# A change to a kernel

A Trainium2 kernel in raw Bass. Each change is traced through the code before it is run; then its result is given, and at the end why.

## The inputs

From the reference program:

~~~python
D_MODEL = 2048
BATCH = 1
SEQ = 256
DEPTH = 2
SSM_WIDTH = D_MODEL // 2
SSM_GROUP = 16
SSM_GROUPS = SSM_WIDTH // SSM_GROUP
SSM_STATE = 64
ATTN_WIDTH = D_MODEL - SSM_WIDTH
HEAD_DIM = 64
ATTN_HEADS = ATTN_WIDTH // (2 * HEAD_DIM)
MIX_WIDTH = SSM_WIDTH + ATTN_WIDTH
IN_WIDTH = 2 * SSM_WIDTH + 4 * ATTN_WIDTH
ROPE_THETA = 10000.0
Q_BLOCK = 128
NORM_EPS = 1e-6
DT_MIN = 1e-3
DT_MAX = 1e-1
DEPTH_2 = 1
CHUNK = 64
PLE_DIM = 256
RW_HEADS = 16
RW_HEAD_DIM = 64
RW_WIDTH = RW_HEADS * RW_HEAD_DIM
RW_DECAY_LORA = 64
RW_A_LORA = 64
RW_GATE_LORA = 160
RW_GN_EPS = 64e-5
RW_COLS = 3 * RW_WIDTH + RW_DECAY_LORA + RW_A_LORA + RW_GATE_LORA
RW_SPLITS = (RW_WIDTH, 2 * RW_WIDTH, 3 * RW_WIDTH, 3 * RW_WIDTH + RW_DECAY_LORA, 3 * RW_WIDTH + RW_DECAY_LORA + RW_A_LORA)
MLA_HEADS = 8
MLA_Q_RANK = 512
MLA_KV_RANK = 512
MLA_NOPE = 128
MLA_ROPE = 64
MLA_V = 128
MLA_COLS = MLA_Q_RANK + MLA_KV_RANK + MLA_ROPE
ROPE_BASE = 10000.0
GATE_COLS = 2 * D_MODEL
D_FF = 5632
def setup_inputs(seed=0):
    out = dict(first_inputs(seed))
    for name, value in second_inputs(seed + 1).items():
        if name != "x":
            out[name + "_2"] = value
    return out
def setup_inputs(seed=0):
    import zlib
    import numpy as np
    out = dict(_drawn_inputs(seed))
    spreads = {}
    factors = {'norm_g': 6.398,
     'ssm_a_re': 64.0,
     'ssm_a_im': 58.544,
     'ssm_b_re': 64.0,
     'ssm_b_im': 64.0,
     'ssm_c_re': 64.0,
     'ssm_c_im': 64.0,
     'ssm_log_step': 64.0,
     'b_glu': 8.0,
     'lam_q1': 3.916,
     'lam_k1': 8.0,
     'lam_q2': 8.0,
     'sub_g': 8.0,
     'rw_w2_2': 28.853,
     'rw_lnx_w_2': 32.752,
     'rw_lnx_b_2': 34.368,
     'mla_q_norm_2': 8.0,
     'mla_kv_norm_2': 8.0,
     'post_mix_norm_2': 3.713,
     'pre_ffn_norm_2': 3.775,
     'conv_b_2': 3.839,
     'post_ffn_norm_2': 18.195,
     'ple_norm_2': 23.62,
     'rw_k_k_2': 3.755,
     'rw_k_a_2': 2.902,
     'rw_r_k_2': 2.995}
    for name, (base, spread) in spreads.items():
        noise = np.random.default_rng([zlib.crc32(name.encode()), seed]).standard_normal(out[name].shape)
        drawn = base * np.exp(spread * noise) if base else spread * noise
        out[name] = __import__('jax').numpy.asarray(drawn.astype(out[name].dtype))
    for name, factor in factors.items():
        out[name] = (out[name] * factor).astype(out[name].dtype)
    return out
~~~

## The kernel

This version passes the check below. Parts that the changes do not touch are left out, as marked.

~~~python
import math
from contextlib import ExitStack
import numpy as np
import concourse.bass as bass
from concourse import mybir
F32 = mybir.dt.float32
FR = mybir.dt.float32r
I32 = mybir.dt.int32
ALU = mybir.AluOpType
ACT = mybir.ActivationFunctionType
AX = mybir.AxisListType.X
MUL, ADD, SUB, MAX, MIN = ALU.mult, ALU.add, ALU.subtract, ALU.max, ALU.min
# ... lines 13 to 18 left out
PCOL = {}
NPAR = 0
for _n, _c in PARAMS:
    PCOL[_n] = NPAR
# ... lines 23 to 29 left out
CCOL = {}
NCON = 0
for _n, _c in CONSTS:
    CCOL[_n] = NCON
# ... lines 34 to 87 left out
class Cursor:
    def __init__(self, at):
        self.at = at
    def alloc(self, n):
        assert not self.at < N1 < self.at + n
        self.at += n
        assert self.at <= N1 + N2, self.at
        return self.at - n
_c = Cursor(0)
RING = _c.alloc(NR * UNIT)
X = _c.alloc(4096)
PAR = _c.alloc(NPAR)
CON = _c.alloc(NCON)
COS = _c.alloc(256)
SIN = _c.alloc(256)
MODC = _c.alloc(96)
GP = _c.alloc(16)
RS = _c.alloc(256)
RS2 = _c.alloc(256)
LAM = _c.alloc(4)
CA = _c.alloc(16)
TMP = _c.alloc(1024)
# ... lines 110 to 120 left out
_c = Cursor(N1)
# ... lines 122 to 128 left out
_c = Cursor(BASE)
AR, BK, Y, G = (_c.alloc(n) for n in (4096, 4096, 2048, 2048))
KPE, KPZ, LO, GD, GD2 = (_c.alloc(256) for _ in range(5))
PL, OMM, OKA, W0H = (_c.alloc(n) for n in (64, 27, 8, 16))
TMPS = _c.at
# ... lines 134 to 144 stand in the diff
_c = Cursor(BASE)
FO, FT, EM, PP = (_c.alloc(n) for n in (4096, 1536, 4096, 512))
# ... lines 147 to 149 left out
class Mem:
    def __init__(self, nc, ctx):
# ... lines 152 to 156 left out
        self.ps = ctx.enter_context(nc.psum_tensor("acc", [128, 8 * 512], F32))
        self.scr_u = nc.dram_tensor("scr_u", (2, 1024, 256), F32).ap()
# ... lines 159 to 171 left out
    def V(self, off, *dims, p0=0, np_=128):
        t, n, o = (self.ar, N1, off) if off < N1 else (self.up, N2, off - N1)
        return bass.AP(tensor=t, offset=p0 * n + o, ap=[[n, np_]] + self.steps(dims))
# ... lines 175 to 177 left out
    def B(self, bank, off, *dims, p0=0, np_=128):
        return bass.AP(tensor=self.ps, offset=p0 * 4096 + bank * 512 + off, ap=[[4096, np_]] + self.steps(dims))
    def par(self, name, j=0, np_=128, p0=0):
        return self.V(PAR + PCOL[name] + j, 1, np_=np_, p0=p0)
    def con(self, name, n=None, j=0, np_=128, p0=0):
        return self.V(CON + CCOL[name] + j, n or dict(CONSTS)[name], np_=np_, p0=p0)
    def mask4(self, name):
        return self.V(CON + CCOL[name], (0, 4), (1, 128))
    def HT(self, j):
        return self.R(HS + 256 * j, 256), self.R(HS + 4096 + 256 * j, 256)
    def HT4(self, g):
        return self.R(HS + 1024 * g, 1024), self.R(HS + 4096 + 1024 * g, 1024)
    def up_tile(self, at, j):
        return self.R(NF + at - N1 + 256 * j, 256)
# ... lines 192 to 225 left out
        self.o, self.name, self.l, self.n, self.bank, self.before = o, name, l, n, bank, before
        self.kind = "xf" if (name, l) == ("w_outm", 1) else kind_of(name, n)
        self.slots = {}
class Timeline:
# ... lines 230 to 234 left out
        self.bgs = []
        self.pend = []
        self.tiles = []
        self.out_of = {}
        self.marks = set()
# ... lines 240 to 260 left out
    def add(self, *beat):
        self.beats.append(beat)
# ... lines 263 to 301 left out
        before, self.bank_user[b] = self.bank_user.get(b), user
# ... lines 303 to 317 left out
    def drain(self, *gens):
        while any(g in self.bgs for g in gens):
            self.bg()
# ... lines 321 to 328 left out
                    self.give(t.slots[of][0], sem, ("ev", t.o))
# ... lines 330 to 332 left out
    def follow(self, bank=None):
# ... lines 334 to 346 left out
        for blk in range(nt * nk):
# ... lines 348 to 428 left out
        for _ in range(20):
# ... lines 430 to 439 left out
        for _ in range(10 if p else 0):
            yield
        self.add("s5_phase", l, p)
        for _ in range(4):
# ... lines 444 to 475 left out
    def final(self):
        for k in range(16):
            self.add("fin", k)
            yield
        for i in range(2):
# ... lines 481 to 504 stand in the diff
            for i, rest in enumerate((3, 1, 1, 2, 3, 2, 2, 1, 1)):
                self.add("mla", h, i)
                for _ in range(rest):
                    yield
    def rms(self, tag, total):
        self.add("rms", tag, total)
    def run(self):
# ... lines 512 to 523 left out
        for n, _ in enumerate(first):
# ... lines 525 to 543 left out
        for l in range(2):
# ... lines 545 to 576 left out
            self.mod_rest = 4
            if l:
# ... lines 579 to 591 stand in the diff
        self.bgs.append(gr)
        self.stream("w_in2", 0, 28, 28, 40, 16, per=4)
# ... lines 594 to 606 stand in the diff
        self.stream("w_brw", 0, 0, 0, 16, 8, per=1)
        self.drain(gm)
        for k in range(8):
            self.add("part", "ya", k)
# ... lines 611 to 665 left out
    def then_inc(self, sem, *keys):
        p = self.port
        p.signals.count(sem, 1, p.name, *keys)
        p.n[sem] = p.n.get(sem, 0) + 1
        p.newest, self.told = (sem, p.n[sem]), True
        if self.ins is not None:
            self.ins.then_inc(p.signals.sems[sem], 1)
# ... lines 673 to 677 left out
    def wait_ge(self, sem, key):
        if self.e is not None:
            self.wait_value(sem, self.signals.value[sem, key])
# ... lines 681 to 697 left out
    def tt(self, o, a, b, op):
        self.begin()
        return self.put(self.e and self.e.tensor_tensor(o, a, b, op))
    def ts(self, o, a, s1, s2, o1, o2=None):
        self.begin()
        if s2 is None:
            return self.put(self.e and self.e.tensor_scalar(o, a, s1, None, o1))
        return self.put(self.e and self.e.tensor_scalar(o, a, s1, s2, o1, o2))
    def stt(self, o, a, s, b, o1, o2):
        self.begin()
        return self.put(self.e and self.e.scalar_tensor_tensor(out=o, in0=a, scalar=s, in1=b, op0=o1, op1=o2))
# ... lines 709 to 711 left out
    def recip(self, o, a):
        self.begin()
        return self.put(self.e and self.e.reciprocal(o, a))
# ... lines 715 to 723 left out
    def act(self, o, a, f, bias=None, scale=1.0, accum=None):
        self.begin()
        kw = {} if accum is None else {"accum_out": accum}
        if f != ACT.Copy:
            kw["bias"] = self.m.con("zero", np_=o.ap[0][1], p0=o.offset // o.ap[0][0]) if bias is None else bias
        return self.put(self.e and self.e.activation(o, a, f, scale=scale, **kw))
    def mm(self, o, l, r, start, stop):
        return self.put(self.e and self.e.matmul(o, l, r, start=start, stop=stop, skip_group_check=True))
# ... lines 732 to 735 left out
        sem = BANK_FREE[tl.tiles[before[1]].kind] if before[0] == "ev" else "mod_dve"
        port.wait_ge(sem, before)
def tile_ready(port, slot):
    i, free = slot
# ... lines 740 to 742 left out
def moving(m, name, l, k):
# ... lines 744 to 755 left out
    if name == "w_brw":
        return m.HT(8 + k), ("yr", k)
    if name == "w_up":
        return m.HT(k), ("hf", k)
    if name == "w_pg":
# ... lines 761 to 773 stand in the diff
        return m.HT(j), QN + 256 * j, ("ya", j)
    if tag == "mx":
        return m.HT(j), mix_tile(j), ("mx", j)
    if tag == "p":
        return m.HT(j), PP + 256 * j, ("p", j)
    src, to = (UT, U8) if tag[0] == "ys" else (QT, KT)
    return (m.up_tile(to, j), m.up_tile(src, j)), src + 256 * j, (tag[0], tag[1], j)
U4 = [(hd, hf) for hd in range(2) for hf in range(2)]
def tensor_program(pe, m, tl, D):
    V, R, B, con = m.V, m.R, m.B, m.con
    def mm(t, k, p, b8):
        if k == 0:
            bank_ready(pe, tl, t.before)
        (r1, r2), key = moving(m, t.name, t.l, k)
        pe.wait_ge("rhs", key)
        pe.wait_ge("w_hi", p)
        M = 32 if (t.name, t.n) == ("w_in2", 26) else 128
        off = p % NS * 2 * HALF + b8 * 128
        o = B(t.bank, 0, 256, np_=M)
        pe.mm(o, R(off, M), r1, k == 0, False)
        pe.mm(o, R(off, M), r2, False, False)
        pe.wait_ge("w_lo", p)
        x = pe.mm(o, R(off + HALF, M), r1, False, k == t.nk - 1)
        told = [("out", t.o)] * (k == t.nk - 1) + [("half", p)] * (b8 == 7)
        if told:
            x.then_inc("mm", *told)
    def ev(t, ph):
# ... lines 801 to 842 left out
        for i, at in enumerate((RS, RS2)):
# ... lines 844 to 930 left out
    def rw(i, s, slot):
        Rf, Kf, Vf = AR + 512 * i + 256, BK + 512 * i + 256, Y + 256 * i
# ... lines 933 to 935 left out
        def four(bank, l, r, n=128):
# ... lines 937 to 943 left out
        if s == 0:
            pe.wait_ge("l_lw", i)
            pe.wait_ge("rw_act", "lora")
            if i:
# ... lines 948 to 966 stand in the diff
            for u, (hd, hf) in enumerate(U4):
                x = pe.mm(B(5 + hd, 256 * hf, 256), half(Af, hd, hf, 128), half(Bf, hd, hf, (256, 2), (1, 128)), True, True)
            x.then_inc("rw_pe", ("ba", i))
            if i:
                pe.wait_ge("rw_act", ("y", i - 1))
            else:
                bank_ready(pe, tl, tl.bank7)
            for hf in range(2):
                pe.tr(B(7, 128 * hf, 128), V(Af + 128 * hf, 128))
            for hf in range(2):
# ... lines 977 to 1039 left out
    def rw_seq(c):
        for hd in range(2):
            p = dict(p0=64 * hd, np_=64)
            pe.wait_ge("rw_dve", ("st", c - 1))
            for i in range(8):
                x = pe.mm(B(3 + hd, 64 * i, 64, **p), V(BK + 512 * i + 64 * c, 64, **p), V(ST_ + 64 * i, 64, **p), True, True)
            x.then_inc("rw_pe", ("tf", c, hd))
# ... lines 1047 to 1071 stand in the diff
            pe.wait_ge("ev_act", ("ev", tl.out_of["q_up", 0, h].o))
# ... lines 1073 to 1079 stand in the diff
                nk = 128 * (qb + 1)
                pe.mm(B(3, 128 * qb, nk), V(QN + 256 * h + 128 * qb, 128), V(KN + 256 * h, nk), True, False)
                x = pe.mm(B(3, 128 * qb, nk), V(QP + 256 * (h // 2) + 128 * qb, 128), V(kp, nk), False, True)
            x.then_inc("mla_pe", ("s", h))
        if i == 5:
            pe.wait_ge("mla_dve", ("w", h))
# ... lines 1086 to 1089 left out
            x.then_inc("mla_pe", ("t", h))
        if i == 7:
            pe.wait_ge("mla_act", ("pt", h))
            pe.wait_ge("ev_act2", ("ev", tl.out_of["kv_up", 0, 8 + h].o))
            v0, v1 = V(VV2 + 128 * h, 128), V(VV2 + 1024 + 128 * h, 128)
            pe.mm(B(5, 0, 128), v0, V(MPT, 128), True, True)
# ... lines 1096 to 1105 stand in the diff
    u, h = tl.part[p]
    return u, ring_at(tl, u) + h * HALF
def scalar_program(act, m, tl, D):
    V, R, B, con, par = m.V, m.R, m.B, m.con, m.par
# ... lines 1110 to 1119 left out
    def hi(p):
        u, src = half_at(tl, p)
# ... lines 1122 to 1132 left out
    def sq(tag, k):
# ... lines 1134 to 1137 left out
        act.act(V(RS, 256), B(3, 0, 256), ACT.Sqrt, bias=con("eps"), scale=1.0 / 2048).then_inc("norm_act", ("sqrt", tag))
    def rms2():
        act.wait_ge("norm_pe", "h2")
        act.act(V(RSH, 256), B(3, 0, 256), ACT.Sqrt, bias=V(LAM, 1), scale=1.0 / 2048)
        act.act(V(RS, 256), B(3, 256, 256), ACT.Sqrt, bias=con("eps"), scale=1.0 / 2048).then_inc("norm_act", ("sqrt", "h2"))
# ... lines 1143 to 1152 left out
    def sqf(g):
# ... lines 1154 to 1156 left out
        act.act(V(RS, 256), B(3, 0, 256), ACT.Sqrt, bias=con("eps"), scale=1.0 / 2048).then_inc("norm_act", ("sqrt", "hf"))
# ... lines 1158 to 1170 left out
        act.act(V(SIN, 256), V(SIN, 256), ACT.Sin).then_inc("table_act", which)
    def part(tag, j):
# ... lines 1173 to 1179 stand in the diff
        elif tag == "yr":
            act.wait_ge("rw_dve", ("yo", 3))
        elif tag == "mx":
# ... lines 1183 to 1190 left out
    def s5_setup(l, i):
# ... lines 1192 to 1198 left out
        if i in (4, 5):
            act.wait_ge("s5_dve", ("p", l, i - 4))
            at = (P1, P2)[i - 4]
# ... lines 1202 to 1217 left out
        both = lambda at: V(at, (CT1 - ARE, 2), (1, 128))
        act.wait_ge("s5_dve", ("ph", l, p))
        act.act(both(ARE), both(ARE), ACT.Sin, bias=con("hpi"), scale=-1.0)
# ... lines 1221 to 1223 left out
        for at, pe_key, to, src, key in ((1, "x", XT, 0, "xt"), (5, "y", YT, 128, "yt"), (7, "yu", U8 + 128 * b, 0, "y")):
# ... lines 1225 to 1232 left out
    def att(l, h, i):
# ... lines 1234 to 1254 left out
        if i == 12:
            act.wait_ge("att_pool", ("rs", l, h))
            for qb in range(2):
                x = act.act(V(APR + 128 * qb, 128), B(5, 128 * qb, 128), ACT.Copy, scale=V(ASS + 2 + qb, 1))
            x.then_inc("att_act", ("yn", l, h))
    def rw_first():
        act.wait_ge("ev_dve", ("ev", tl.out_of["w_in2", 0, 26].o))
# ... lines 1262 to 1280 stand in the diff
            act.act(V(BT, (128, 2), (64, 2), (1, 64)), B(7, 256, (64, 2), (128, 2), (1, 64)), ACT.Copy).then_inc("rw_act", ("bt", i))
        if s == 5:
            act.wait_ge("rw_pe", ("tkv", i))
            act.act(V(KTT, (128, 2), (64, 2), (1, 64)), B(7, 0, (64, 2), (128, 2), (1, 64)), ACT.Copy)
            act.act(V(VTK, (128, 2), (64, 2), (1, 64)), B(7, 256, (64, 2), (128, 2), (1, 64)), ACT.Copy).then_inc("rw_act", ("kv", i))
# ... lines 1286 to 1298 left out
        if s == 10:
            act.wait_ge("rw_pe", ("a1", i))
            act.act(V(QTT, 4, 192), B(3, 0, (256, 4), (1, 192)), ACT.Copy).then_inc("rw_act", ("a1", i))
        if s == 11:
            act.wait_ge("rw_pe", ("a2", i))
            act.act(V(Q0T, 4, 192), B(5, 0, (256, 4), (1, 192)), ACT.Copy).then_inc("rw_act", ("a2", i))
        if s == 14:
# ... lines 1306 to 1317 stand in the diff
            for qb in range(2):
                p = V(MPR + 128 * qb, 128 * (qb + 1))
                x = act.act(p, p, ACT.Exp, bias=V(MNM + 2 + qb, 1), scale=192 ** -0.5, accum=V(MSM + qb, 1))
            x.then_inc("mla_act", ("p", h))
        if i == 6:
            act.wait_ge("mla_pe", ("t", h))
            act.act(V(MPT, 384), B(4, 0, 384), ACT.Copy).then_inc("mla_act", ("pt", h))
# ... lines 1325 to 1328 left out
        act.wait_ge(sem, ("ev", t.o))
        s = tile_ready(act, t.slots[max(t.slots)])
        act.act(V(s, 256), V(src, 256), ACT.Square).then_inc("sq_act", ("ev", t.o))
    def ev(t, ph):
# ... lines 1333 to 1348 left out
        elif t.kind in ("v", "v2") and ph == 2:
            hd = (n - 8) // 4
# ... lines 1351 to 1355 left out
        elif t.kind == "ga":
# ... lines 1357 to 1361 left out
            act.act(V(VT_ + 512 * i, 32, 8), B(b, 0, (1, 32), (32, 8)), ACT.Identity, bias=par("b_glu", l * 16 + n // 2),
                    scale=0.5).then_inc("ev_act", key)
        elif t.kind == "gb":
            j = n // 2
            if ph == 0:
                act.wait_ge("glu_dve", ("gp", l))
                act.act(V(VT_ + 512 * (j % 2) + 256, 32, 8), B(b, 0, (1, 32), (32, 8)), ACT.Tanh, bias=V(GP + j, 1),
                        scale=0.25).then_inc("ev_act", key)
# ... lines 1370 to 1375 left out
        elif t.kind == "xf" and ph == 1:
# ... lines 1377 to 1380 left out
            act.wait_ge("mm", ("out", tl.out_of["w_in", 1, 47].o))
            act.act(m.HT(n)[0], x, ACT.Copy, scale=V(GPM + n, 1)).then_inc("h_act", (2, n))
        elif t.kind == "rw" and ph == 1:
            act.wait_ge("ev_rs", key)
            np_ = 32 if n == 26 else 128
            act.act(V(rw_place(n), 256, np_=np_), V(TMP + 256 * t.slots[0][0], 256, np_=np_), ACT.Copy, scale=V(OMM + n, 1, np_=np_)).then_inc("ev_act", key)
        elif t.kind == "cq" and ph == 1:
# ... lines 1388 to 1394 stand in the diff
            act.wait_ge("mm", ("out", tl.out_of["w_brw", 0, 15].o))
            act.act(m.HT(n)[0], V(mix_tile(n), 256), ACT.Copy).then_inc("part_act", ("mx", n))
        elif t.kind == "mo" and ph == 0:
            act.act(V(tile_ready(act, t.slots[0]), 256), pv, ACT.Square, scale=0.5).then_inc("sq_act", key)
            act.wait_ge("rw_dve", "init")
            act.act(V(MO + 256 * n, 256), pv, ACT.Copy, scale=V(GP + n, 1)).then_inc("ev_act", key)
        elif t.kind in ("up0", "up1"):
            j, part = n // 2, n % 2
            if ph == 1:
# ... lines 1404 to 1406 left out
                act.act(V(FT + 256 * part, 256), V(TMP + 256 * t.slots[0][0], 256), ACT.Identity, bias=par("conv_b", j + 44 * part),
                        scale=V(PAR + PCOL["conv_w"] + j + 44 * part + 176, 1)).then_inc("ev_act", key)
# ... lines 1409 to 1420 left out
        elif t.kind == "d1" and ph == 1:
            square(t, FO + 256 * n, "ev_dve")
            act.act(V(FO + 256 * n, 256), V(FO + 256 * n, 256), ACT.Copy, scale=par("post_ffn", n)).then_inc("g_act", key)
        elif t.kind == "pg" and ph == 2:
            square(t, EM + 256 * n, "em_dve")
# ... lines 1426 to 1432 stand in the diff
    act.begin()
def rw_place(n):
    return (AR + 512 * n + 256 if n < 8 else BK + 512 * (n - 8) + 256 if n < 16 else Y + 256 * (n - 16) if n < 24
            else (LO, GD, GD2)[n - 24])
PI_LO = 3.1415925
def vector_program(dve, m, tl, D):
    V, R, B, con, par = m.V, m.R, m.B, m.con, m.par
# ... lines 1440 to 1467 left out
    def lo(p):
        u, src = half_at(tl, p)
# ... lines 1470 to 1476 left out
    def recip(tag):
        dve.wait_ge("norm_act", ("sqrt", tag))
        dve.recip(V(RS, 256), V(RS, 256))
# ... lines 1480 to 1487 left out
        dve.tt(V(QT, 2, np_=64), V(PAR + PCOL["lam"], 2, np_=64), V(PAR + PCOL["lam"] + 2, 2, np_=64), MUL)
# ... lines 1489 to 1506 left out
        scale = MODC + 48 * l + 16 + 4 * i
# ... lines 1508 to 1528 left out
        to, src, key = parted(m, tag, j)
# ... lines 1530 to 1608 left out
        both = lambda at: V(at, (gap, 2), (1, 128))
# ... lines 1610 to 1676 left out
    def rw_zero():
# ... lines 1678 to 1680 left out
        dve.ts(V(GP, 16), V(PAR + PCOL["post_mix"], 16), 0.5, None, MUL)
        dve.memset(V(KPZ, 256, np_=64), 0.0).then_inc("rw_dve", "init")
    def rw_first():
# ... lines 1684 to 1689 stand in the diff
        quad = lambda bank, off: B(bank, off, (256, 4), (1, 128))
        f4 = lambda base: V(base, 4, 128)
        if s == 1:
            dve.wait_ge("rw_act", ("ld", i))
            dve.ts(V(LD, 256), V(LD, 256), -0.5 * EXPMH, -0.5 * EXPMH, MUL, ADD)
            dve.scan(V(CU, 256), con("scm"), V(LD, 256))
            dve.ts(V(AA, 256), V(AA, 256), 0.5, 0.5, MUL, ADD)
            t = tile_ready(dve, slot)
# ... lines 1698 to 1712 stand in the diff
        if s == 3:
            dve.tt(V(LD, 256), V(CU, 256), V(LD, 256), SUB).then_inc("rw_dve", ("ld2", i))
            dve.wait_ge("rw_act", ("ex", i))
# ... lines 1716 to 1758 left out
    def rw_seq(c):
# ... lines 1760 to 1762 left out
        for hd in range(2):
            p = dict(p0=64 * hd, np_=64)
            dve.wait_ge("rw_pe", ("tf", c, hd))
            dve.tt(V(D2, 8, 64, **p), B(3 + hd, 0, 8, 64, **p), V(PL + c, (8, 8), (0, 64), **p), MUL)
            y = V(Y + 32 * c, (256, 8), (1, 32), **p)
            dve.wait_ge("rw_pe", ("ty", c, hd))
            dve.tt(y, y, B(5 + hd, 0, 8, 32, **p), ADD)
        dve.tt(V(ST_, 8, 64), V(D2, 8, 64), V(AR + 64 * c, (512, 8), (1, 64)), ADD).then_inc("rw_dve", ("st", c))
    def rw_post(i, s):
# ... lines 1772 to 1799 stand in the diff
            dve.tt(V(MPR, 128), B(3, 0, 128), con("chk"), ADD)
            dve.copy(V(MPR + 128, 128), B(3, 128, 128))
            dve.tt(V(MPR + 256, 128), B(3, 256, 128), con("chk"), ADD).then_inc("mla_dve", ("s", h))
# ... lines 1803 to 1812 left out
    def post(tag, g):
        src, stream, sem = {"mo": (MO, "w_out2", "ev_act"), "fo": (FO, "w_down1", "g_act"), "em": (EM, "w_pg", "g_act")}[tag]
        t, x = V(src + 1024 * g, 4, 256), V(X + 1024 * g, 1024)
        dve.wait_ge(sem, ("ev", tl.out_of[stream, 0, 4 * g + 3].o))
# ... lines 1817 to 1823 left out
    def ev(t, ph):
# ... lines 1825 to 1827 left out
        if t.kind in ("rw", "kpe", "cq", "gate", "up0", "up1") and ph == 0:
            np_ = 32 if t.kind == "rw" and n == 26 else 128
            at = tile_ready(dve, t.slots[0])
# ... lines 1831 to 1836 left out
        elif t.kind in ("rope", "qp", "kpe") and ph == 2:
            if t.kind == "rope":
                hd = (n - 8) // 4
# ... lines 1840 to 1897 left out
        elif t.kind in ("up0", "up1") and ph == 2:
            j, part = n // 2, n % 2
            w, o = PAR + PCOL["conv_w"] + j + 44 * part, FT + 256 * part
            dve.wait_ge("ev_act", key)
            at = TMP + 256 * t.slots[0][0]
# ... lines 1903 to 1929 left out
        elif t.kind == "pg":
            x = V(EM + 256 * n, 256)
            if ph == 1:
                dve.wait_ge("ev_act", key)
                dve.stt(x, s, 1.0, x, ADD, MUL).then_inc("em_dve", key)
            if ph == 3:
# ... lines 1936 to 1942 stand in the diff
    dve.begin()
def gpsimd_program(pool, m, tl, D):
    V = m.V
    def pos2():
        pool.wait_ge("mm", ("out", tl.out_of["w_glu", 1, 15].o))
# ... lines 1948 to 1983 left out
    def att(l, h, i):
# ... lines 1985 to 1992 left out
        if i == 11:
            pool.wait_ge("att_act", ("ss", l, h))
            pool.ts(V(ASS, 2), V(ASS, 2), 1e-6, None, ADD).then_inc("att_pool", ("sum", l, h))
            pool.wait_ge("att_pool", ("sum", l, h))
            pool.tt(V(ASS + 2, 2), V(ASS, 2), V(AMH, 2), ALU.pow).then_inc("att_pool", ("rs", l, h))
    def rw_first():
        pool.wait_ge("rw_dve", "gd")
# ... lines 2000 to 2027 stand in the diff
    gates = [0]
    def gate(n):
        while gates[0] < min(n + 4, 32):
            k = gates[0]
            pool.wait_ge(*spilled[k])
            if k < 4:
                pool.wait_ge("rhs", ("yr", 7))
# ... lines 2035 to 2040 left out
    def sqf(g):
# ... lines 2042 to 2046 left out
    def ff_first():
        pool.wait_ge("rhs", ("hf", 15))
        pool.dma(V(PP, 2, 256), D["p"], "l_p", 0)
    def ev(t, ph):
# ... lines 2051 to 2067 left out
        elif (t.kind, ph) in (("cq", 2), ("gate", 1)):
            i, to = t.slots[0][0], n + 20 if t.kind == "cq" else n - 36
# ... lines 2070 to 2083 left out
        elif t.kind == "bmla" and ph == 0:
            gate(16 + n)
    for beat, *of in tl.beats:
# ... lines 2087 to 2093 stand in the diff
def sync_program(sp, m, tl, D, out):
    V = m.V
# ... lines 2096 to 2104 left out
    def s5_u8(l, half):
        for j in range(4 * half, 4 * half + 4):
            sp.wait_ge(f"u{j}", l)
        for q in range(8):
            src = bass.AP(tensor=m.scr_u.tensor, offset=m.scr_u.offset + l * 262144 + half * 131072 + (7 - q) * 32,
                          ap=[[256, 16], [4096, 32], [1, 32]])
            sp.dma(V(U8 + 1024 * half, 32, 32, p0=16 * q, np_=16), src, f"s5_u8{half}", (l, q))
    def post(tag, g):
# ... lines 2113 to 2120 left out
def build_program(nc, D, out):
    plan = Timeline().order
    tl = Timeline(Timeline(plan=plan).units, plan=plan)
    signals = Signals()
    with ExitStack() as ctx:
# ... lines 2126 to 2136 left out
        with nc.Block() as block:
            @block.sync
            def _(e):
# ... lines 2140 to 2174 left out
    src = {
        "c": g["c"], "norm_g": g["norm_g"], "b_ada": g["b_ada"], "b_glu": g["b_glu"], "final_g": g["final_g"],
        "ssm_d": g["ssm_d"], "sub_g": g["sub_g"], "pre_mix": g["pre_mix_norm_2"], "mu": g["rw_mu_2"],
        "w0": g["rw_w0_2"], "a0": g["rw_a0_2"], "k_k": g["rw_k_k_2"], "k_a": g["rw_k_a_2"], "r_k": g["rw_r_k_2"],
        "lnx_w": g["rw_lnx_w_2"], "lnx_b": g["rw_lnx_b_2"], "q_norm": g["mla_q_norm_2"],
        "kv_norm": g["mla_kv_norm_2"], "post_mix": g["post_mix_norm_2"], "pre_ffn": g["pre_ffn_norm_2"],
# ... lines 2181 to 2193 left out
    st = np.broadcast_to(g["ssm_log_step"][:, None, :], (2, 128, 64))
# ... lines 2195 to 2239 left out
~~~

## The check

Each version is built for the chip and then run in the instruction-level simulator with its race detector on. The run must end, and the outputs must be finite and agree with the reference within bounds. A version can fail by a data race, a semaphore race, a deadlock, NaN or inf, wrong values, a read of memory that it has not written, or a refusal by the build. The simulator fills memory that was never written with NaN and refuses most reads of bytes that still belong to an earlier tile. The race detector takes semaphore waits and drains, with what follows from them, as order. Queue order serves between TensorE's matmuls and transposes, except in the row-tile case below; on another engine it does not order a compute instruction's write after an earlier compute instruction's read, whatever the distance. It also counts as data races, when nothing orders them, two engines on one PSUM bank and 32-partition quadrant, reads included; two matmuls from different row tiles of one tiling mode into one bank and quadrant; and two Pool instructions in which different Q7 cores both read or both write the same 16 partitions, the cores being counted from each operand's start partition. A wait on an engine's compute instruction covers its earlier compute instructions. Most reads of SBUF or PSUM bytes last written under another tensor's name are refused, padding included.

## Change 1, to the kernel above

~~~diff
--- before.py
+++ after.py
@@ -134,11 +134,14 @@
 DD, OO, MRB, DT, MRK, EE, D2, D2T = (_c.alloc(512) for _ in range(8))
 Q0T, QTT, BTM = (_c.alloc(n) for n in (768, 768, 1024))
 BT, KTT, KE, VTK = (_c.alloc(256) for _ in range(4))
+KNR, VR, CQR = _c.alloc(32), _c.alloc(32), _c.alloc(4)
 _c = Cursor(TMPS)
 LD, CU, AA, KK, RT1, RT2, LW = (_c.alloc(n) for n in (256, 256, 256, 256, 256, 256, 384))
 ST_ = DD
 QN, QP, KN, VV2 = AR, AR + 2048, BK, BK + 2048
-CQ = TMPS + 1536
+SQK = D2
+SQY = (MRB, DT, D2, D2T)
+CQ, CQH = Q0T, BT
 MPR, MPT, MSM, MNM = TMPS + 1024, TMPS + 1408, TMPS + 1792, TMPS + 1800
 GT = TMPS
 MO = BK
@@ -481,24 +484,60 @@
             for _ in range(4):
                 yield
             self.add("tables", 2, i)
+    def keys(self):
+        while ("w_in2", 0, 15) not in self.marks:
+            yield
+        for i in range(8):
+            self.add("kk", i)
+            yield
+        yield
+        self.add("kkn")
+        yield
     def rwkv(self):
         self.add("rw_first")
         yield
         for i in range(8):
+            while i == 3 and ("w_in2", 0, 35) not in self.marks:
+                yield
             for s, rest in enumerate((1, 1, 1, 3, 1, 1, 1, 1, 1, 1, 1, 1, 1, 1, 1)):
                 slot = self.take("rw") if s in (1, 2) else None
                 self.add("rw", i, s, slot)
                 if slot:
                     self.give(slot[0], "sl", ("rw", i, s))
+                if i == 3 and s in (0, 2):
+                    self.add("cq_norm", s // 2)
                 for _ in range(rest):
                     yield
+        self.add("extras", 0)
+        for g in range(2):
+            self.add("cq_load", g)
         for c in range(1, 8):
             self.add("rw_seq", c)
+            for k in (2 * c - 8, 2 * c - 7):
+                if k >= 0:
+                    self.add("cq", k)
+                if 0 <= k < 4:
+                    self.add("part", "cq", k)
             yield
-        for i in range(4):
-            for s in range(3):
+        self.add("extras", 1)
+        for s in range(3):
+            for i in range(4):
                 self.add("rw_post", i, s)
-                if s != 1 or True:
+                if s == 2 and i < 2:
+                    self.add("extras", i + 2)
+                if s != 1 or i % 2:
+                    yield
+            for _ in range((1, 0, 0)[s]):
+                yield
+            if s == 1:
+                self.add("rw_std")
+                yield
+                yield
+    def splits(self):
+        for tag, ks in (("cq", range(4, 8)), ("yr", range(8))):
+            for k in ks:
+                self.add("part", tag, k)
+                if k % 2:
                     yield
     def mla(self):
         for h in range(8):
@@ -579,13 +618,13 @@
                 self.add("pos2")
             self.stream("w_outm", l, 8 * l, 0, 16, 8, per=4)
         self.ready("w_in2", 0)
-        gf = self.final()
+        gf, gk = self.final(), self.keys()
         def late():
             self.add("rms2")
             self.add("rw_zero")
-            self.bgs.append(gf)
+            self.bgs += [gf, gk]
         self.stream("w_in2", 0, 0, 0, 28, 16, late=late)
-        self.drain(gf)
+        self.drain(gf, gk)
         self.bank7 = self.bank_user[7]
         self.banks = [0, 1, 2]
         gr = self.rwkv()
@@ -594,13 +633,10 @@
         self.drain(gr)
         self.bank_user[6] = self.bank_user[7] = None
         self.banks = [0, 1, 2, 6, 7]
-        for m in range(2):
-            self.add("cq", m)
-            for k in range(4):
-                self.add("part", "cq", 4 * m + k)
-        for k in range(8):
-            self.add("part", "yr", k)
+        gs = self.splits()
+        self.bgs.append(gs)
         self.stream("q_up", 0, 0, 0, 12, 4)
+        self.drain(gs)
         self.stream("kv_up", 0, 0, 0, 16, 4)
         gm = self.mla()
         self.bgs.append(gm)
@@ -761,13 +797,16 @@
         return m.HT(k), ("xs", k // 4)
     if name in ("w_down0", "w_down1"):
         return m.FP(k), ("ft", k + 22 * (name == "w_down1"))
-    tag = {"q_up": "cq", "w_bmla": "ya", "w_out2": "mx", "w_ple": "p"}[name]
+    if name == "q_up":
+        return parted(m, "cq", k)[0], ("cq", k)
+    tag = {"w_bmla": "ya", "w_out2": "mx", "w_ple": "p"}[name]
     return m.HT(k), (tag, k)
 def mixed(m, j):
     return m.up_tile(KT, j), m.up_tile(QT, j)
 def parted(m, tag, j):
     if tag == "cq":
-        return m.HT(j), CQ + 256 * j, ("cq", j)
+        to = m.HT(j) if j >= 4 else (m.up_tile(CQH, j), m.up_tile(CQ, j))
+        return to, CQ + 256 * j, ("cq", j)
     if tag == "yr":
         return m.HT(8 + j), Y + 256 * j, ("yr", j)
     if tag == "ya":
@@ -948,19 +987,21 @@
                 pe.wait_ge("rw_dve", ("af", i - 1))
             else:
                 pe.wait_ge("norm_act", ("sqrt", "h2"))
+            pe.wait_ge("rw_dve", "kr")
             pe.mm(B(3, 0, 256), V(LW, 128, np_=64), V(LO, 256, np_=64), True, True)
             pe.mm(B(4, 0, 256), V(LW, 128, p0=64, np_=64), V(LO, 256, p0=64, np_=64), True, True).then_inc("rw_pe", ("d", i))
+            over(3, 256, KNR + 2 * i).then_inc("rw_pe", ("kk", i))
             pe.wait_ge("rw_dve", "gd")
             pe.mm(B(5, 0, 256), V(LW + 128, 128), V(GD, 256), True, False)
             pe.mm(B(5, 0, 256), V(LW + 256, 128, np_=32), V(GD2, 256, np_=32), False, True).then_inc("rw_pe", ("g", i))
         if s == 2:
-            pe.wait_ge("rw_dve", ("k2", i))
             pe.wait_ge("rw_act", ("ld", i))
-            pe.mm(B(3, 0, 256), con("blk"), V(RT1, 256), True, True).then_inc("rw_pe", ("k2", i))
             pe.wait_ge("rw_dve", ("rk", i))
             pe.mm(B(4, 0, 256), con("blk"), V(RT2, 256), True, True).then_inc("rw_pe", ("rk", i))
         if s == 4:
             pe.wait_ge("rw_dve", ("z", i))
+            if i == 3:
+                pe.wait_ge("mla_act", "cqb")
             for u, (hd, hf) in enumerate(U4):
                 x = pe.mm(B(3 + hd, 256 * hf, 256), half(Bf, hd, hf, 128), half(Af, hd, hf, (256, 2), (1, 128)), True, True)
             x.then_inc("rw_pe", ("ab", i))
@@ -1047,25 +1088,53 @@
             for i in range(8):
                 x = pe.mm(B(5 + hd, 32 * i, 32, **p), V(ST_ + 64 * i, 64, **p), V(G + 256 * i + 32 * c, 32, **p), True, True)
             x.then_inc("rw_pe", ("ty", c, hd))
+    def heads(bank, at, squares):
+        for th in range(2):
+            x = pe.mm(B(bank, at + 16 * th, 2), V(squares + 128 * th, 128), V(CON + CCOL["blk"], (64, 2)), True, True)
+        return x
+    def over(bank, at, columns):
+        for th in range(2):
+            for hd in range(2):
+                x = pe.mm(B(bank, at + 128 * th, 128, p0=64 * hd, np_=64), V(columns + 16 * th + hd, (0, 64)), con("ident"), True, True)
+        return x
+    def kk(i):
+        pe.wait_ge("s5_act", ("ks", 1, 15))
+        pe.wait_ge("rw_act", ("ksq", i))
+        heads(4, 2 * i, SQK + 256 * i).then_inc("rw_pe", ("ksq", i))
     def rw_post(i, s):
         if s == 0:
             pe.wait_ge("rw_dve", ("st", 7))
+            if i >= 2:
+                pe.wait_ge("rw_dve", ("sq", i - 2))
+            for h in range(2):
+                x = pe.mm(B(3 + i % 2, 256 * h, 256), con("blk"), V(Y + 512 * i + 256 * h, 256), True, True)
+            x.then_inc("rw_pe", ("mean", i))
         if s == 1:
-            pe.wait_ge("rw_dve", ("sq", i))
-            if i:
-                pe.wait_ge("rw_act", ("std", i - 1))
-        if s < 2:
-            src = Y + 512 * i if s == 0 else MRB
+            pe.wait_ge("rw_act", ("sq", i))
             for h in range(2):
-                x = pe.mm(B(3 + s, 256 * h, 256), con("blk"), V(src + 256 * h, 256), True, True)
-            x.then_inc("rw_pe", ("mean" if s == 0 else "var", i))
-    def cq(g):
-        if g == 0:
+                x = heads(5, 4 * i + 2 * h, SQY[i] + 256 * h)
+            x.then_inc("rw_pe", ("var", i))
+        if s == 2:
+            pe.wait_ge("rw_dve", "vr")
+            if i >= 2:
+                pe.wait_ge("rw_dve", ("yr", i - 2))
+            for h in range(2):
+                x = over(3 + i % 2, 256 * h, VR + 4 * i + 2 * h)
+            x.then_inc("rw_pe", ("std", i))
+    def cq_norm(s):
+        if s == 0:
+            for n in range(8):
+                pe.wait_ge("sum_dve", ("ev", tl.out_of["w_in2", 0, 28 + n].o))
+            for a, at in enumerate((RS, RS2)):
+                for th in range(2):
+                    x = pe.mm(B(4, 256 + 2 * a + th, 1), V(at + 128 * th, 128), con("ones", 1), True, True)
+            x.then_inc("mla_pe", "cqs")
+        else:
+            pe.wait_ge("mla_dve", "cqr")
             for a in range(2):
-                for n in range(4):
-                    pe.wait_ge("sum_dve", ("ev", tl.out_of["w_in2", 0, 28 + 4 * a + n].o))
-                pe.wait_ge("rw_act", ("std", 3))
-                pe.mm(B(3 + a, 0, 256), con("ones"), V((RS, RS2)[a], 256), True, True).then_inc("mla_pe", ("cq", a))
+                for th in range(2):
+                    x = pe.mm(B(5 - a, 256 + 128 * th, 128), V(CQR + 2 * a + th, (0, 128)), con("ident"), True, True)
+            x.then_inc("mla_pe", "cqb")
     def mla(h, i):
         kp = KPE if h % 2 == 0 else KPZ
         if i == 0:
@@ -1073,7 +1142,7 @@
             pe.wait_ge("ropes", ("ev", tl.out_of["q_up", 0, 8 + h // 2].o))
             pe.wait_ge("ev_act", ("ev", tl.out_of["kv_up", 0, h].o))
             pe.wait_ge("kpe_dve", 0)
-            pe.wait_ge("mla_act", ("cq", 1))
+            pe.wait_ge("rw_dve", ("yo", 3))
             if h:
                 pe.wait_ge("mla_dve", ("s", h - 1))
             for qb in range(2):
@@ -1096,10 +1165,12 @@
             pe.mm(B(5, 128, 128), v0, V(MPT + 128, 128), True, False)
             pe.mm(B(5, 128, 128), v1, V(MPT + 256, 128), False, True).then_inc("mla_pe", ("o", h))
     play = dict(mm=mm, ev=ev, mod=mod, modend=modend, sq=sq, rms=rms, rms2=rms2, rmsf=rmsf, lam=lam, s5_prep=s5_prep, s5_run=s5_run, att=att,
-                rw=rw, rw_seq=rw_seq, rw_post=rw_post, cq=cq, mla=mla)
+                rw=rw, rw_seq=rw_seq, rw_post=rw_post, kk=kk, cq_norm=cq_norm, mla=mla)
     for beat, *of in tl.beats:
         if beat in play:
             play[beat](*of)
+def extra_places(i):
+    return (MRK, EE) if i % 2 == 0 else (DD, OO)
 def ring_at(tl, u):
     return (RING, RING + UNIT, RING + 2 * UNIT, KT)[tl.place[u]]
 def half_at(tl, p):
@@ -1173,7 +1244,7 @@
         to, src, key = parted(m, tag, j)
         free = {"yr": ("w_in2", 0, 67), "ya": ("w_brw", 0, 15), "mx": ("w_bmla", 0, 15), "p": ("w_up", 0, 87),
                 "cq": ("w_in2", 0, 67)}
-        if isinstance(tag, str):
+        if isinstance(tag, str) and (tag != "cq" or j >= 4):
             act.wait_ge("mm", ("out", tl.out_of[free[tag]].o))
         if tag == "cq":
             act.wait_ge("mla_dve", ("cq", j))
@@ -1262,19 +1333,26 @@
         act.act(V(LO, 256, np_=64), V(LO, 256, np_=64), ACT.Tanh)
         act.act(V(GD, 256), V(GD, 256), ACT.Tanh, scale=0.5)
         act.act(V(GD2, 256, np_=32), V(GD2, 256, np_=32), ACT.Tanh, scale=0.5).then_inc("rw_act", "lora")
+    def kk(i):
+        act.wait_ge("ev_dve", ("ev", tl.out_of["w_in2", 0, 8 + i].o))
+        act.act(V(SQK + 256 * i, 256), V(rw_place(8 + i), 256), ACT.Square, scale=par("k_k", i)).then_inc("rw_act", ("ksq", i))
+    def kkn():
+        act.wait_ge("rw_pe", ("ksq", 7))
+        act.act(V(KNR, 32), B(4, 0, 32), ACT.Sqrt).then_inc("rw_act", "kn")
+    bonus = {}
     def rw(i, s, slot):
         if s == 1:
             act.wait_ge("rw_pe", ("d", i))
             act.act(V(LD, 256), B(3, 0, 256), ACT.Tanh, bias=V(W0H + i, 1), scale=0.5)
             act.act(V(AA, 256), B(4, 0, 256), ACT.Tanh, bias=V(W0H + 8 + i, 1), scale=0.5).then_inc("rw_act", ("ld", i))
         if s == 2:
-            act.wait_ge("rw_pe", ("k2", i))
-            act.act(V(RT1, 256), B(3, 0, 256), ACT.Sqrt).then_inc("rw_act", ("kn", i))
+            bonus[i] = V(TMP + 256 * slot[0], 256)
         if s == 3:
             act.wait_ge("rw_dve", ("ld2", i))
             act.act(V(RT1, 256), V(CU, 256), ACT.Exp)
             act.act(V(RT2, 256), V(CU, 256), ACT.Exp, scale=-1.0)
             act.act(V(LD, 256), V(LD, 256), ACT.Exp).then_inc("rw_act", ("ex", i))
+            act.act(bonus[i], bonus[i], ACT.Identity, bias=par("lnx_b", i)).then_inc("rw_act", ("bo", i))
         if s == 4:
             act.wait_ge("rw_pe", ("tab", i))
             act.act(V(Q0T, (384, 2), (192, 2), (1, 64)), B(7, 0, (64, 2), (128, 2), (1, 64)), ACT.Copy)
@@ -1306,12 +1384,20 @@
             act.wait_ge("rw_pe", ("y", i))
             act.act(V(Y + 256 * i, 256), B(7, 0, 256), ACT.Copy).then_inc("rw_act", ("y", i))
     def rw_post(i, s):
-        if s == 2:
-            act.wait_ge("rw_pe", ("var", i))
-            act.act(V(DT, 512), B(4, 0, 512), ACT.Sqrt, bias=con("gneps"), scale=1.0 / 64).then_inc("rw_act", ("std", i))
-    def cq(g):
-        act.wait_ge("mla_pe", ("cq", g))
-        act.act(V(RS, 256), B(3 + g, 0, 256), ACT.Sqrt, bias=con("eps"), scale=1.0 / 512).then_inc("mla_act", ("cq", g))
+        if s == 0:
+            act.wait_ge("rw_dve", ("sq", i))
+            act.act(V(SQY[i], 512), V(Y + 512 * i, 512), ACT.Square).then_inc("rw_act", ("sq", i))
+    def rw_std():
+        act.wait_ge("rw_pe", ("var", 3))
+        act.act(V(VR, 32), B(5, 0, 32), ACT.Sqrt, bias=con("gneps"), scale=1.0 / 64).then_inc("rw_act", "std")
+    def cq_norm(s):
+        if s == 0:
+            act.wait_ge("mla_pe", "cqs")
+            act.act(V(CQR, 4), B(4, 256, 4), ACT.Sqrt, bias=con("eps"), scale=1.0 / 512).then_inc("mla_act", "cqs")
+        else:
+            act.wait_ge("mla_pe", "cqb")
+            act.act(V(RS, 256), B(5, 256, 256), ACT.Copy)
+            act.act(V(RS2, 256), B(4, 256, 256), ACT.Copy).then_inc("mla_act", "cqb")
     def mla(h, i):
         if i == 3:
             act.wait_ge("mla_dve", ("nm", h))
@@ -1388,7 +1474,7 @@
             square(t, TMP + 256 * t.slots[0][0], "ev_rs")
         elif t.kind in ("qn", "kn"):
             if t.kind == "qn":
-                act.wait_ge("rw_dve", ("yo", 3))
+                act.wait_ge("rw_dve", ("st", 7))
             act.act(V((QN if t.kind == "qn" else KN) + 256 * n, 256), pv, ACT.Copy).then_inc("ev_act", key)
         elif t.kind == "bmla" and ph == 1 and n >= 8:
             act.wait_ge("mx_dve", n)
@@ -1426,7 +1512,7 @@
             act.act(V(EM + 256 * n, 256), V(EM + 256 * n, 256), ACT.Copy, scale=par("ple_norm", n)).then_inc("g_act", key)
     play = dict(begin=begin, hi=hi, modrow=modrow, sq=sq, rms=rms, rms2=rms2, rmsf=rmsf, h=h, hf=hf, sqf=sqf, xs=xs, lam=lam, tables=tables, part=part,
                 s5_setup=s5_setup, s5_prep=s5_prep, s5_sine=s5_sine, s5_run=s5_run, s5_out=s5_out, att=att, rw_first=rw_first, rw=rw,
-                rw_post=rw_post, cq=cq, mla=mla, ev=ev)
+                kk=kk, kkn=kkn, rw_post=rw_post, rw_std=rw_std, cq_norm=cq_norm, mla=mla, ev=ev)
     for beat, *of in tl.beats:
         if beat in play:
             play[beat](*of)
@@ -1684,6 +1770,10 @@
         dve.wait_ge("rw_act", "lora")
         dve.ts(V(GD, 256), V(GD, 256), 0.5, 0.5, MUL, ADD)
         dve.ts(V(GD2, 256, np_=32), V(GD2, 256, np_=32), 0.5, 0.5, MUL, ADD).then_inc("rw_dve", "gd")
+    def kkn():
+        dve.wait_ge("rw_act", "kn")
+        dve.ts(V(KNR, 32), V(KNR, 32), 1e-12, None, MAX)
+        dve.recip(V(KNR, 32), V(KNR, 32)).then_inc("rw_dve", "kr")
     def rw(i, s, slot):
         Rf, Kf, Vf = AR + 512 * i + 256, BK + 512 * i + 256, Y + 256 * i
         Af, Bf = AR + 512 * i, BK + 512 * i
@@ -1698,15 +1788,11 @@
             dve.wait_ge("rw_pe", ("g", i))
             dve.copy(V(t, 256), B(5, 0, 256)).then_inc("rw_dve", ("gs", i))
         if s == 2:
-            dve.ts(V(KK, 256), V(Kf, 256), par("k_k", i), None, MUL)
-            dve.tt(V(RT1, 256), V(KK, 256), V(KK, 256), MUL).then_inc("rw_dve", ("k2", i))
+            dve.wait_ge("rw_pe", ("kk", i))
+            dve.stt(V(KK, 256), V(Kf, 256), par("k_k", i), B(3, 256, 256), MUL, MUL)
             dve.ts(V(RT2, 256), V(AA, 256), par("k_a", i), V(OKA + i, 1), MUL, ADD)
             dve.tt(V(Kf, 256), V(Kf, 256), V(RT2, 256), MUL)
             dve.stt(V(RT2, 256), V(Rf, 256), par("r_k", i), V(Kf, 256), MUL, MUL).then_inc("rw_dve", ("rk", i))
-            dve.wait_ge("rw_act", ("kn", i))
-            dve.ts(V(RT1, 256), V(RT1, 256), 1e-12, None, MAX)
-            dve.recip(V(RT1, 256), V(RT1, 256))
-            dve.tt(V(KK, 256), V(KK, 256), V(RT1, 256), MUL)
             t = tile_ready(dve, slot)
             dve.wait_ge("rw_pe", ("rk", i))
             dve.tt(V(t, 256), B(4, 0, 256), V(Vf, 256), MUL).then_inc("rw_dve", ("bo", i))
@@ -1772,28 +1858,30 @@
         y = V(Y + 512 * i, 512)
         if s == 0:
             dve.wait_ge("rw_pe", ("mean", i))
-            dve.stt(y, B(3, 0, 512), -1.0 / 64, y, MUL, ADD)
-            dve.tt(V(MRB, 512), y, y, MUL).then_inc("rw_dve", ("sq", i))
+            dve.stt(y, B(3 + i % 2, 0, 512), -1.0 / 64, y, MUL, ADD).then_inc("rw_dve", ("sq", i))
         if s == 2:
-            b, g = (DD, OO) if i % 2 == 0 else (MRK, EE)
-            dve.wait_ge("rw_act", ("std", i))
-            dve.recip(V(DT, 512), V(DT, 512))
-            dve.tt(y, y, V(DT, 512), MUL)
+            b, g = extra_places(i)
+            dve.wait_ge("rw_pe", ("std", i))
+            dve.tt(y, y, B(3 + i % 2, 0, 512), MUL).then_inc("rw_dve", ("yr", i))
+            dve.wait_ge(f"l_bo{i % 2}", i)
             for h in range(2):
                 yh = V(Y + 512 * i + 256 * h, 256)
-                dve.ts(yh, yh, par("lnx_w", 2 * i + h), par("lnx_b", 2 * i + h), MUL, ADD)
-            dve.wait_ge(f"l_bo{i % 2}", i)
-            dve.tt(y, y, V(b, 512), ADD)
+                dve.stt(yh, yh, par("lnx_w", 2 * i + h), V(b + 256 * h, 256), MUL, ADD)
             dve.wait_ge(f"l_gg{i % 2}", i)
             dve.tt(y, y, V(g, 512), MUL).then_inc("rw_dve", ("yo", i))
-    def cq(g):
-        dve.wait_ge("mla_act", ("cq", g))
-        dve.recip(V(RS, 256), V(RS, 256))
+    def rw_std():
+        dve.wait_ge("rw_act", "std")
+        dve.recip(V(VR, 32), V(VR, 32)).then_inc("rw_dve", "vr")
+    def cq_norm(s):
+        if s == 0:
+            dve.wait_ge("mla_act", "cqs")
+            dve.recip(V(CQR, 4), V(CQR, 4)).then_inc("mla_dve", "cqr")
+    def cq(k):
+        g, src = k // 4, V(CQ + 256 * k, 256)
+        dve.wait_ge("mla_act", "cqb")
         dve.wait_ge(f"l_cq{g}", g)
-        for k in range(4):
-            src = V(CQ + 1024 * g + 256 * k, 256)
-            dve.stt(src, src, V(PAR + PCOL[("q_norm", "kv_norm")[g]] + k, 1), V(RS, 256), MUL,
-                    MUL).then_inc("mla_dve", ("cq", 4 * g + k))
+        dve.stt(src, src, V(PAR + PCOL[("q_norm", "kv_norm")[g]] + k % 4, 1), V((RS, RS2)[g], 256), MUL,
+                MUL).then_inc("mla_dve", ("cq", k))
     def mla(h, i):
         if i == 1:
             dve.wait_ge("mla_pe", ("s", h))
@@ -1936,7 +2024,8 @@
                 add_square(t, n == 0, RS2)
     play = dict(begin=begin, lo=lo, modend=modend, recip=recip, rms2=rms2, lam=lam, tables=tables, gp=gp, h=h, hf=hf, xs=xs, fin=fin, part=part,
                 s5_setup=s5_setup, s5_prep=s5_prep, s5_phase=s5_phase, s5_run=s5_run, s5_out=s5_out, att=att, glu_first=glu_first,
-                rw_zero=rw_zero, rw_first=rw_first, rw=rw, rw_seq=rw_seq, rw_post=rw_post, cq=cq, mla=mla, post=post, ev=ev)
+                rw_zero=rw_zero, rw_first=rw_first, rw=rw, kkn=kkn, rw_seq=rw_seq, rw_post=rw_post, rw_std=rw_std, cq_norm=cq_norm, cq=cq,
+                mla=mla, post=post, ev=ev)
     for beat, *of in tl.beats:
         if beat in play:
             play[beat](*of)
@@ -2000,28 +2089,21 @@
         pool.dma(V(LW, 384), D["lora"][0], "l_lw", 0)
     def rw(i, s, slot):
         if s in (1, 2):
-            pool.wait_ge("rw_dve", (("gs", "bo")[s - 1], i))
+            pool.wait_ge(("rw_dve", "rw_act")[s - 1], (("gs", "bo")[s - 1], i))
             pool.dma(m.scr_g[(32, 40)[s - 1] + i], V(TMP + 256 * slot[0], 256), f"sl{slot[0]}", ("rw", i, s))
         if s == 10 and i < 7:
             pool.wait_ge("rw_pe", ("e3", i))
             pool.dma(V(LW, 384), D["lora"][i + 1], "l_lw", i + 1)
     spilled = {}
     def extras(i):
-        b, g = (DD, OO) if i % 2 == 0 else (MRK, EE)
+        b, g = extra_places(i)
+        free = (("rw_act", ("y", 7)), ("rw_dve", ("st", 7)), ("rw_dve", ("yo", 0)), ("rw_dve", ("yo", 1)))[i]
+        pool.wait_ge(*free)
         for place, at, sem in ((b, 40, f"l_bo{i % 2}"), (g, 32, f"l_gg{i % 2}")):
             for n in range(2):
                 pool.wait_ge(*spilled[at + 2 * i + n])
             pool.dma(V(place, 2, 256), m.scr_g[at + 2 * i:at + 2 * i + 2].rearrange("n p t -> p n t"), sem, i)
-    def rw_post(i, s):
-        if s == 0:
-            if i == 0:
-                pool.wait_ge("rw_dve", ("st", 7))
-                extras(0)
-            pool.wait_ge("rw_dve", ("sq", i))
-            if i < 3:
-                extras(i + 1)
-    def cq(g):
-        pool.wait_ge("rw_dve", ("yo", 3))
+    def cq_load(g):
         for n in range(4):
             pool.wait_ge(*spilled[48 + 4 * g + n])
         pool.dma(V(CQ + 1024 * g, 4, 256), m.scr_g[48 + 4 * g:52 + 4 * g].rearrange("n p t -> p n t"), f"l_cq{g}", g)
@@ -2087,7 +2169,7 @@
         if beat == "rw" and of[1] in (1, 2):
             spilled[(32, 40)[of[1] - 1] + of[0]] = (f"sl{of[2][0]}", ("rw", of[0], of[1]))
     play = dict(begin=begin, pos2=pos2, s5_setup=s5_setup, s5_first=s5_first, s5_prep=s5_prep, s5_y=s5_y, att=att, rw_first=rw_first,
-                rw=rw, rw_post=rw_post, cq=cq, sqf=sqf, ff_first=ff_first, ev=ev)
+                rw=rw, extras=extras, cq_load=cq_load, sqf=sqf, ff_first=ff_first, ev=ev)
     for beat, *of in tl.beats:
         if beat in play:
             play[beat](*of)
~~~

### Trace

1. The diff, hunk by hunk.
- Layout: new `KNR` (32), `VR` (32), `CQR` (4); `SQK = D2`; `SQY = (MRB, DT, D2, D2T)`; `CQ, CQH = Q0T, BT`.
- Timeline: new `keys` (beats `kk`, `kkn`), `cq_norm` at i = 3, `extras`, `cq_load`, `cq` and `part cq` inside the `rw_seq` loop, `rw_post` loops swapped, `rw_std`, `splits`.
- `run`: `gk` drained with `gf`; `splits` runs under the `q_up` stream.
- `moving`/`parted`: cq tiles 0..3 use `up_tile(CQH, j)` and `up_tile(CQ, j)`.
- PE `rw`: wait `kr`, `over(3, 256, ...)` at s = 0, the `k2` matmul removed, wait `cqb` at i = 3, s = 4.
- PE `heads`, `over`, `kk`, `rw_post` (banks 3, 4, 5), `cq_norm` (banks 4, 5); `mla` waits on `yo 3`.
- ACT: `kk`, `kkn`, bonus bias add on a `TMP` slot, `rw_post`, `rw_std`, `cq_norm`; `qn` waits on `st 7`.
- DVE: `kkn`, `stt` reading `B(3, 256, 256)`, `rw_post`, `rw_std`, `cq_norm`, `cq`.
- Pool: spill waits on `rw_act bo`; `extras`, `cq_load`.

2. Layout, offsets from `TMPS` in words: DD 0, OO 512, MRB 1024, DT 1536, MRK 2048, EE 2560, D2 3072, D2T 3584, Q0T 4096, QTT 4864, BTM 5632, BT 6656, KTT 6912, KE 7168, VTK 7424, KNR 7680. `SQK` takes 8 × 256 = 2048 words, 3072..5120, over D2, D2T, Q0T and the start of QTT. `CQ` covers 4096..6144, and `CQH` covers 6656..7680, ending exactly at `KNR`. LD..LW end at 1920. No new name overlaps another that is live in its phase. Growth is 68 words; the space total cannot be formed.

3. Bank 3 in `rw`, PE at s = 0. The new order is: `B(3, 0, 256)` from rows 0..63; `B(4, 0, 256)` from rows 64..127, signalling `("d", i)`; then `over(3, 256, KNR + 2 * i)`, four matmuls signalling `("kk", i)`. For i = 0, `over` writes bank 3, columns 256..383 and 384..511, on partitions 0..63 and 64..127, so all four quadrants.

4. Bank 3 in `rw`, ACT at s = 1:
`act.wait_ge("rw_pe", ("d", i))`
`act.act(V(LD, 256), B(3, 0, 256), ACT.Tanh, ...)`
This reads bank 3, columns 0..255, on 128 partitions. Does anything order this read against the `over` writes? The signal `("d", i)` is attached to the second matmul, and `over` comes after it in the PE queue, so the wait does not cover `over`. If `d` is count n of `rw_pe`, `kk` is n + 1, and ACT waits for n only.

5. Could an earlier ACT wait already cover `("kk", i)`? The ACT beats before `rw(i, 1)` include `hi` beats that wait on `mm`. The timeline gives s = 0 a rest of 1, so one `yield` lies between s = 0 and s = 1. For i = 0..2 the `w_in2` stream from tile 28 is running, so a stream matmul issued after `over` may carry a signal that ACT waits on before s = 1. The stream and `ev` code is left out. Such cover needs a half's last matmul (a tile's last is one) and an ACT beat that waits for it, directly or through another engine, to fall in that one gap; with `per=4` and 8 matmul blocks per half, a half ends less often than once per gap. Eight values of i would all need it.

6. The other direction: does PE wait for ACT before `over`? The waits ahead of it are `l_lw`, `lora`, `af i-1` or `sqrt h2`, and `kr`. The wait `("rw_act", ("ld", i))` stands at s = 2, after `over`. Neither side orders the pair. The Trainium skill, in PSUM — Partial Sum Buffer, states that a TensorE write and a ScalarE read on one bank and quadrant collide even at disjoint columns, and that guarding goes by bank and quadrant, not by address. The check counts this pair as a data race. It arises first at i = 0 and again for each i.

7. A second question at the same place concerns row tiles. `B(3, 0, 256)` uses K = 64 at row 0 with M = 128, while `over` uses K = 128 with M = 64. These are different tiling modes, so the row-tile clause, which names one tiling mode, does not take the pair.

8. DVE read `B(3, 256, 256)` at s = 2 waits on `("kk", i)`, which covers the writes. Against the ACT read of bank 3: DVE at s = 1 works on `LD` after `dve.wait_ge("rw_act", ("ld", i))`, which covers both Tanh reads. The instruction has one PSUM input, as allowed. This closes.

9. `cq_norm` at i = 3. The beat `cq_norm(0)` follows `rw(3, 0)` on PE and writes `B(4, 256 + 2 * a + th, 1)`, columns 256..259, after the `d` signal. ACT runs its own `cq_norm(0)` beat before `rw(3, 1)`, waiting on `mla_pe cqs`, so its bank 4 reads follow those writes. That wait also covers `over` for i = 3 alone, which corrects step 5: seven values of i are exposed, not eight.
`cq_norm(1)` writes bank 5 and bank 4 at columns 256..511 after `rw(3, 2)`. DVE read `B(5, 0, 256)` at s = 1, and PE waited on `("rk", 3)`, a later DVE instruction, so bank 5 is ordered. DVE then reads `B(4, 0, 256)` after `("rw_pe", ("rk", 3))`, while PE goes on, after waiting only on `cqr` (an earlier DVE signal), to write `B(4, 256 + 128 * th, 128)`. That is a second unordered pair on bank 4, met later than the one in step 6.

10. `kk` and `kkn`. `heads(4, 2 * i, ...)` writes columns 2i, 2i+1 and 16+2i, 17+2i; i = 0..7 fills 0..31. `kkn` reads them after `("ksq", 7)`. `over` reads `KNR + 2 * i + 16 * th + hd`, at most index 31, after `kr`. The indices agree. Other users of bank 4 in that phase (`s5`) are left out.

11. `rw_post`. At s = 0 banks alternate 3, 4, and `("sq", i - 2)` frees the bank. At s = 1 `heads(5, 4 * i + 2 * h, ...)` fills columns 0..15 and 16..31. `rw_std` reads after `("var", 3)`. At s = 2, `vr` follows ACT `std`, PE `var 3`, ACT `sq 3` and DVE `sq 3`, so the bank reads of s = 0 are covered, and `("yr", i - 2)` covers reuse. ACT's writes to `SQY[2] = D2` follow DVE `sq 2`, which follows `st 7`, the last reader of D2.

12. Bonus path. ACT's in-place add at s = 3 follows its wait on DVE `ld2`, issued after DVE `bo`, so the tile is written. Pool spills after `rw_act bo`. The bias `lnx_b` is folded in once, and removed from `rw_post`. `extras(1)` writes DD, which is `ST_`, after `st 7`; `cq_load` follows `extras(0)` and its wait on `("y", 7)` on the Pool queue.

13. Weighing. The earliest fault in printed lines is step 6: `over` writes bank 3 while ACT's Tanh reads bank 3, with no semaphore chain between them, from i = 0 on. Step 9 gives a second conflict on bank 4 at i = 3. Both can be hidden only by incidental waits in code left out. A build refusal of the step-0 stationary operand in `over` is possible but is not shown by the printed lines. The forecast is a data race on a PSUM bank.

Verdict before the run: it fails with a data race (chance of passing: 7 in 100).

### Result

The version failed with a data race.

~~~text
PsumBankConflict: PSUM bank conflict (core 0): Activation READ(acc) and the earlier PE WRITE(acc) both use PSUM bank 3, partitions 0-31, and nothing orders them: the earlier instruction is PE instruction #9826 and engine Activation is only synchronized with PE instructions through #9823.
Prior Instruction I-12473 :  PE Matmult out=[dt.float32@acc_set+1920:[[4096, 64], [1, 128]]] in=[dt.float32@arena_set+10981:[[25348, 128], [1, 128]], dt.float32@upper_set+11139:[[11264, 128], [0, 64]]] start_tensor_calc=True stop_tensor_calc=True tile_size=(128, 64) tile_position=(0, 0) 
Current Instruction I-29470 : ACT Activation wait:S[s_w_hi]>=349 out=[dt.float32@upper_set+3443:[[11264, 128], [1, 256]]] in=[dt.float32@acc_set+1536:[[4096, 128], [1, 256]], dt.float32@upper_set+3427:[[11264, 128], [1, 1]], 0.5, 0] func=ActivationFunctionType.Tanh  update:S[s_act_step]++1
~~~

## Trying a fix

Step 6 found it: PE #9826 is `over`'s third matmul for i = 0 (1920 = 3 * 512 + 384), after `("d", 0)`, #9823; ACT's Tanh reads bank 3 at 1536. The signal must follow `over`. Step 9's bank 4 pair needs a wait on `("bo", 3)`.

~~~diff
--- before.py
+++ after.py
@@ -989,7 +989,7 @@
                 pe.wait_ge("norm_act", ("sqrt", "h2"))
             pe.wait_ge("rw_dve", "kr")
+            over(3, 256, KNR + 2 * i).then_inc("rw_pe", ("kk", i))
             pe.mm(B(3, 0, 256), V(LW, 128, np_=64), V(LO, 256, np_=64), True, True)
             pe.mm(B(4, 0, 256), V(LW, 128, p0=64, np_=64), V(LO, 256, p0=64, np_=64), True, True).then_inc("rw_pe", ("d", i))
-            over(3, 256, KNR + 2 * i).then_inc("rw_pe", ("kk", i))
             pe.wait_ge("rw_dve", "gd")
             pe.mm(B(5, 0, 256), V(LW + 128, 128), V(GD, 256), True, False)
@@ -1132,4 +1132,5 @@
         else:
             pe.wait_ge("mla_dve", "cqr")
+            pe.wait_ge("rw_dve", ("bo", 3))
             for a in range(2):
                 for th in range(2):
~~~

With `over` issued first, ACT's wait on `("d", i)` covers every bank 3 write of that phase; the columns are disjoint and each matmul starts afresh, so values stay. DVE's `("bo", 3)` depends only on earlier PE work, so the added wait closes no cycle. No space is added. The main risk is a further fault behind the first, in the reused `CQ`, `CQH` or `SQY` areas, whose left-out readers cannot be checked. Chance of passing: 70 in 100.

The patched version passed the check.

The pass confirms that the patch cures the bank 3 race. The wait on `("bo", 3)` follows from the code, but no run tested it alone; neither hunk ran on a chip. The Tanh reads now wait for `over`; at i = 3 they already did, through `("mla_pe", "cqs")`. The change keeps all that it set out to do. "Depends only on earlier PE work" is false: `("bo", 3)` also needs ScalarE's `("ld", 3)` and `tile_ready(dve, slot)`.

## Why change 1 failed

The Trainium skill, PSUM — Partial Sum Buffer, gives the rule: two engines on one bank and quadrant collide even at disjoint columns, and guarding goes by bank and quadrant. The base kernel had the same Tanh read, but its next bank 3 write, the `k2` matmul, came after the `ld` wait. On a chip (not run) an overlap would raise a collision error and can give wrong reads.

The trace in hindsight. The forecast was right. Steps 4 and 6 decided it. One clause is too wide: step 6 has the fault arise "again for each i", but at i = 3 ScalarE's wait on `("mla_pe", "cqs")` covers `over`, as step 9 finds while naming only step 5 as corrected. Step 5 rested on left-out stream code and guessed the cover to be rare; the message settles that no incidental wait covered the pair at i = 0. The build accepted the step-0 operand of `over`, which closes the doubt of step 13. The second fault of step 9, `cq_norm` writing bank 4 against VectorE's read of `B(4, 0, 256)`, was never reported: the first run stopped before it, and the patched version orders the pair by its wait on `("bo", 3)`. Step 10 left other bank 4 users unchecked; the patched version passed with them as they were.

To carry over. When a change puts a new matmul into spare columns of a PSUM bank, list every other engine's access to that bank and quadrant, and check that its waits, directly or through other engines, reach a signal on the new matmul or a later one, or that TensorE waits in the same sense for that access before the new matmul. Disjoint columns give no protection.
